# A change to a kernel

A Trainium2 kernel in Tile. Each change is traced through the code before it is run; then its result is given, and at the end why.

## The inputs

From the reference program:

~~~python
D_MODEL = 1024
BATCH = 1
SEQ = 256
DEPTH = 1
D_MIX = D_MODEL
D_CONV = D_MIX // 2
CONV_GROUPS = 8
D_GLA = D_MIX - D_CONV
GLA_HEADS = 4
HEAD_V = D_GLA // GLA_HEADS
HEAD_K = HEAD_V // 2
D_GLA_K = GLA_HEADS * HEAD_K
GATE_RANK = 16
GATE_NORMALIZER = 16.0
CHUNK = 64
D_FF = 2816
CONV_WIDTH = 3
EPS = 1e-6
SPLIT_SIZES = (D_CONV, D_CONV, D_CONV,
               D_GLA_K, D_GLA_K, D_GLA, D_GLA,
               GATE_RANK, GATE_RANK)
D_IN = sum(SPLIT_SIZES)
QBLK = 128
P_DIM = 256
MLA_HEADS = 8
Q_LORA = 256
KV_LORA = 128
NOPE_D = 64
ROPE_D = 32
V_D = 64
ROPE_THETA = 10000.0
ML_HEADS = 4
ML_HD = 128
ML_W = ML_HEADS * ML_HD
CONV_K = 4
MIX_W = MLA_HEADS * V_D + ML_W
IN_W = Q_LORA + KV_LORA + ROPE_D + ML_W + ML_W + ML_HEADS + ML_HEADS
N_GROUPS = 4
EXPERTS_PER_GROUP = 8
N_EXPERTS = N_GROUPS * EXPERTS_PER_GROUP
TOP_K = 2
D_EXPERT = 256
MOE_BLK = 128
_drawn_inputs = setup_inputs
def setup_inputs(seed=0):
    out = dict(first_inputs(seed))
    for name, value in second_inputs(seed + 1).items():
        if name != "x":
            out[name + "_2"] = value
    return out
def setup_inputs(seed=0):
    import zlib
    import numpy as np
    out = dict(_drawn_inputs(seed))
    spreads = {}
    factors = {'gate_bias_fwd': 2.871,
     'gate_bias_bwd': 2.804,
     'q_norm_g_2': 8.0,
     'kv_norm_g_2': 7.984,
     'conv_b_2': 3.882,
     'b_igate_2': 64.0,
     'mh_norm_g_2': 13.791,
     'ml_skip_2': 24.863,
     'b_router_group_2': 64.0,
     'b_router_expert_2': 42.057,
     'norm_ple_g_2': 64.0,
     'norm_ffn_g_2': 6.189}
    for name, (base, spread) in spreads.items():
        noise = np.random.default_rng([zlib.crc32(name.encode()), seed]).standard_normal(out[name].shape)
        drawn = base * np.exp(spread * noise) if base else spread * noise
        out[name] = jnp.asarray(drawn.astype(out[name].dtype))
    for name, factor in factors.items():
        out[name] = (out[name] * factor).astype(out[name].dtype)
    return out
~~~

## The kernel

This version passes the check below. Parts that the changes do not touch are left out, as marked.

~~~python
import math
from contextlib import ExitStack
import numpy as np
import concourse.bass as bass
import concourse.tile as tile
from concourse import mybir
FT = mybir.dt.float32
FR = mybir.dt.float32r
BF = mybir.dt.bfloat16
I32 = mybir.dt.int32
U32 = mybir.dt.uint32
AF = mybir.ActivationFunctionType
OP = mybir.AluOpType
AX = mybir.AxisListType
PSUM = bass.MemoryType.PSUM
T = 256
D = 1024
KT = 8
FF = 22
EPS = 1e-6
LAG = 2
COLS = {}
def _col_layout():
    at = 0
    for name, n in (("g_mix", 8), ("g_mix_post", 8), ("g_ffn", 8), ("g_ffn_post", 8), ("conv_a", 12),
                    ("gate_bias", 4), ("head_norm", 1), ("conv_ffn", 132), ("g_mix2", 8), ("g_q", 2),
                    ("g_kv", 1), ("conv_w", 16), ("conv_b", 4), ("mh_norm", 4), ("ml_skip", 4),
                    ("g_moe", 8), ("g_ple", 8), ("gate_if", 2), ("rope", 4), ("slot", 16)):
        COLS[name] = (at, n)
        at += n
    return at
NCOL = _col_layout()
class Act:
    SETS = {AF.Exp: "natural_log_exp_and_others", AF.Ln: "natural_log_exp_and_others", AF.Silu: "silu_and_others",
            AF.Tanh: "silu_and_others", AF.Sin: "silu_and_others"}
    def __init__(self, tc):
        self.tc, self.eng = tc, tc.nc.scalar
        self.dma_start = self.eng.dma_start
        self.now, self.users, self.load, self.block = None, [], None, None
    def order(self, later, earlier):
        self.tc.add_manual_dep(later, earlier.name, mybir.DependencyInfo(mybir.DependencyClass.NoSync,
                                                                         mybir.DependencyReason.DATA), reason="table set")
    def table(self, name):
        b = self.tc.nc.cur_bb
        if b is not self.block:
            self.block, self.users, self.load = b, [], None
        if name != self.now:
            ld = self.eng.preload_act_table_set(name).ins
            for u in self.users:
                self.order(ld, u)
            self.now, self.users, self.load = name, [], ld
    def activation(self, out, in_, func, **kw):
        name = self.SETS.get(func)
        if name:
            self.table(name)
        i = self.eng.activation(out, in_, func, **kw)
        if name:
            if self.load is not None:
                self.order(i.ins, self.load)
            self.users.append(i.ins)
        return i
class Kern:
    def __init__(self, ctx, tc, I, out, dump=None):
        self.ctx, self.tc, self.I, self.out, self.dump = ctx, tc, I, out, dump
        self.nc = tc.nc
        self.V, self.A, self.PE, self.SP, self.G = self.nc.vector, Act(tc), self.nc.tensor, self.nc.sync, self.nc.gpsimd
    def col(self, name, i=0, rows=slice(None)):
        at, n = COLS[name]
        return self.cols[rows, at + i:at + i + 1]
    def copy_r(self, out, in_, scale=1.0):
        self.A.activation(out, in_, AF.Copy, scale=scale)
    def split(self, hl, src, scale=None):
        if scale is None:
            self.A.activation(hl[:, 0], src, AF.Copy)
            self.V.tensor_tensor(hl[:, 1], src, hl[:, 0].bitcast(FT), op=OP.subtract)
        else:
            self.A.activation(hl[:, 0], src, AF.Copy, scale=scale)
            self.V.scalar_tensor_tensor(hl[:, 1], src, scale, hl[:, 0].bitcast(FT), op0=OP.mult, op1=OP.subtract)
    def mm3(self, ps, wH, wL, xH, xL, first, last):
        mm = self.PE.matmul
        mm(ps, wH, xH, start=first, stop=False, skip_group_check=True)
        mm(ps, wH, xL, start=False, stop=False, skip_group_check=True)
        mm(ps, wL, xH, start=False, stop=last, skip_group_check=True)
    def mm(self, ps, lhsT, rhs, first=True, last=True):
        self.PE.matmul(ps, lhsT, rhs, start=first, stop=last, skip_group_check=True)
    def rsqrt(self, out, src):
        self.A.activation(out, src, AF.Ln, bias=self.epsc[:, 0:1])
        self.A.activation(out, out, AF.Exp, scale=-0.5)
    def acc(self, name="acc"):
        return self.pp.tile([128, 512], FT, name=name, tag="acc", bufs=4)
    def bank(self, name="mm"):
        return self.pp.tile([128, 512], FT, name=name, tag="mm", bufs=4)
    def stream_init(self, raw, hl):
        self.raw_bufs, self.hl_bufs = raw, hl
        self.pages, self.where = [], []
        self.n_load = self.n_prep = self.n_take = 0
        self.raw_t, self.hl_t = {}, {}
    def stream_add(self, dram, n_units):
        for u in range(n_units):
            if u % 2 == 0:
                self.pages.append((dram[u // 2], min(2, n_units - u)))
            self.where.append((len(self.pages) - 1, u % 2))
    def _load(self):
        j = self.n_load
        if j < len(self.pages):
            src, n = self.pages[j]
            t = self.wring.tile([128, 2048], FT, name="raw", tag="raw", bufs=self.raw_bufs)
            self.SP.dma_start(t[:, 0:n * 1024], src[:, 0:n * 1024])
            self.raw_t[j] = t
            self.n_load += 1
    def _prep(self):
# ... lines 112 to 115 left out
        hl = self.wring.tile([128, 2, 1024], FR, name="hl", tag="hl", bufs=self.hl_bufs)
# ... lines 117 to 119 left out
        if i == self.pages[pg][1] - 1:
            del self.raw_t[pg]
            while self.n_load < min(len(self.pages), pg + 1 + self.raw_bufs):
                self._load()
    def take(self):
        u = self.n_take
        while self.n_prep <= u:
            self._prep()
        self.n_take += 1
        return self.hl_t.pop(u)
    def pump(self):
        while self.n_prep < min(self.n_take + self.hl_bufs - 1, len(self.where)):
            self._prep()
    def strips(self, extra=None, bank=None):
        bank = bank or self.bank
        ps = [bank(), bank()]
        for j in range(4):
            w = self.take().rearrange("p a (k n) -> p a k n", k=2)
            for k in range(2):
# ... lines 139 to 141 left out
                for s in range(4):
                    ms = slice(s * 128, (s + 1) * 128)
                    self.mm3(ps[s // 2][:, (s % 2) * T:(s % 2 + 1) * T], w[:, 0, k, ms], w[:, 1, k, ms],
                             self.xH[:, kt], self.xL[:, kt], kt == 0 and s % 2 == 0, kt == KT - 1)
            self.pump()
        return [p.rearrange("p (a t) -> p a t", a=2) for p in ps]
    def rows_product(self, acc, hls, acts, first, last):
        for b in range(4):
            for i, (hl, a) in enumerate(zip(hls, acts)):
                for s in range(2):
                    ms = slice((2 * b + s) * 128, (2 * b + s + 1) * 128)
                    self.mm3(acc[b][:, s * T:(s + 1) * T], hl[:, 0, ms], hl[:, 1, ms], a[:, 0], a[:, 1],
                             first and i == 0 and s == 0, last and i == len(hls) - 1)
    def run(self):
        tc, nc, ctx = self.tc, self.nc, self.ctx
        self.const = ctx.enter_context(tc.tile_pool(name="const", bufs=1))
        self.pp = ctx.enter_context(tc.tile_pool(name="psum", bufs=1, space=PSUM))
        self.wring_cm = tc.tile_pool(name="wring", bufs=1, side="right")
# ... lines 160 to 165 left out
        self.lp = ctx.enter_context(tc.tile_pool(name="long", bufs=1, reuse_waits="tile"))
        with tc.tile_pool(name="b1", bufs=1) as self.b1:
            bm_cm = tc.tile_pool(name="bm", bufs=1)
# ... lines 169 to 178 left out
    def consts(self):
        nc, V, A, G = self.nc, self.V, self.A, self.G
        c = self.const
        jp = self.bm.tile([128, 128], I32, name="jp")
        G.iota(jp, pattern=[[1, 128]], base=0, channel_multiplier=-1)
        self.ident = c.tile([128, 128], FT, name="ident")
        V.tensor_scalar(self.ident, jp, 0, None, op0=OP.is_equal)
        self.ident1 = self.bm.tile([128, 128], FT, name="ident1")
        V.tensor_scalar(self.ident1, self.ident, 1.0, None, op0=OP.add)
        self.upper = c.tile([128, 128], I32, name="upper")
        V.tensor_scalar(self.upper, jp, 0, None, op0=OP.is_gt)
        self.ones = c.tile([128, 128], FT, name="ones")
        G.memset(self.ones, 1.0)
        self.onesh = c.tile([128, 128], FT, name="onesh")
        G.memset(self.onesh, 1.0 / 128)
    def mixer(self, bm_cm):
        nc, V, A, G, PE, SP = self.nc, self.V, self.A, self.G, self.PE, self.SP
        I, b1, c, bm = self.I, self.b1, self.const, self.bm
        mm, mm3, col = self.mm, self.mm3, self.col
        self.cols = c.tile([128, NCOL], FT, name="cols")
        xT = self.xT = c.tile([128, KT, T], FT, name="xT", tag="c8")
        lr_raw = bm.tile([128, KT, 32], FT, name="lr_raw")
        gup = bm.tile([128, 512], FT, name="gup")
# ... lines 202 to 210 left out
        self.onesD = c.tile([128, 128], FT, name="onesD")
        G.memset(self.onesD, 1.0 / D)
        self.epsc = c.tile([128, 2], FT, name="epsc")
        G.memset(self.epsc[:, 0:1], EPS)
        G.memset(self.epsc[:, 1:2], 1.0)
        xHL = self.lp.tile([128, 2, KT, T], FR, name="xHL", tag="hlA")
        sq = b1.tile([128, KT, T], FT, name="sq", tag="w8", bufs=3)
        lrw = bm.tile([128, 2, KT, 32], FR, name="lrw")
# ... lines 219 to 231 left out
        rb = bm.tile([128, T], FT, name="rb")
        rb2 = bm.tile([128, T], FT, name="rb2")
        rb_b2 = rb[:, None, :].to_broadcast([128, 2, T])
        rb2_b2 = rb2[:, None, :].to_broadcast([128, 2, T])
        lrT = bm.tile([128, T], FT, name="lrT")
        V.memset(lrT, 0.0)
        p_lr = self.acc()
        def lr(kt):
            mm3(p_lr[0:32, 0:T], lrw[:, 0, kt], lrw[:, 1, kt], xH[:, kt], xL[:, kt], kt == 0, kt == KT - 1)
# ... lines 241 to 249 left out
        q = bm.tile([128, 2, T], FT, name="q")
        k = bm.tile([128, 2, T], FT, name="k")
# ... lines 252 to 254 left out
        mn = bm.tile([128, 4, T], FT, name="mn", tag="g4", bufs=6)
        e = bm.tile([128, 4, T], FT, name="e", tag="g4", bufs=6)
        cum = bm.tile([128, 4, 2, 128], FT, name="cum", tag="g4", bufs=6)
        cm = bm.tile([128, 4, 2, 128], FT, name="cm", tag="g4", bufs=6)
        ep = bm.tile([128, 4, T], FT, name="ep", tag="g4", bufs=6)
        en = bm.tile([128, 4, T], FT, name="en", tag="g4", bufs=6)
        fac = bm.tile([128, 4], FT, name="fac")
        qd = bm.tile([128, 2, 2, T], FT, name="qd", tag="m4", bufs=5)
        kd = bm.tile([128, 2, 2, T], FT, name="kd", tag="m4", bufs=5)
        for s in range(4):
            src = ppre[s // 2][:, (s % 2) * T:(s % 2 + 1) * T]
            A.activation(e[:, s], src, AF.Abs, bias=col("gate_bias", s))
            V.tensor_scalar(mn[:, s], src, col("gate_bias", s), 0.0, op0=OP.add, op1=OP.min)
        A.activation(e, e, AF.Exp, scale=-1.0)
        A.activation(e, e, AF.Ln, bias=self.epsc[:, 1:2])
# ... lines 270 to 301 left out
        rcol = bm.tile([128, 2], FT, name="rcol")
        v = bm.tile([128, 2, 512], FT, name="v", tag="m4", bufs=5)
# ... lines 304 to 307 left out
        at = bm.tile([128, 2, 2, 2, 128], FT, name="at")
# ... lines 309 to 320 left out
        ktok = bm.tile([128, 4, 128], FT, name="ktok")
# ... lines 322 to 328 left out
        sgo = bm.tile([128, 4, T], FT, name="sgo", tag="m4", bufs=5)
        for g, pg in enumerate(self.strips()):
            V.tensor_tensor(sgo[:, 2 * g:2 * g + 2], pg, rb_b2, op=OP.mult)
        st = bm.tile([128, 4, T], FT, name="st", tag="m4", bufs=5)
# ... lines 333 to 345 left out
        yHL = self.lp.tile([128, 2, KT, T], FR, name="yHL", tag="hlB")
        cvt = lambda n: bm.tile([128, 2, T], FT, name=n, tag="cv", bufs=5)
        def conv_out(i0, u, pb):
            a = cvt("ca")
            for i in range(2):
                A.activation(a[:, i], u[:, i], AF.Copy, scale=col("conv_a", 4 + i0 + i))
                V.scalar_tensor_tensor(a[:, i, 1:], u[:, i, :-1], col("conv_a", i0 + i), a[:, i, 1:], op0=OP.mult,
                                       op1=OP.add)
                V.scalar_tensor_tensor(a[:, i, :-1], u[:, i, 1:], col("conv_a", 8 + i0 + i), a[:, i, :-1], op0=OP.mult,
                                       op1=OP.add)
            V.tensor_tensor(a, a, rb_b2, op=OP.mult)
            V.tensor_tensor(a, pb, a, op=OP.mult)
            self.split(yHL[:, :, i0:i0 + 2], a)
# ... lines 359 to 364 left out
        osq = bm.tile([128, 4, T], FT, name="osq", tag="g4", bufs=6)
        ro = bm.tile([128, 4, T], FT, name="ro", tag="g4", bufs=6)
        ob = bm.tile([128, 4, T], FT, name="ob", tag="g4", bufs=6)
# ... lines 368 to 398 left out
        xHL = self.lp.tile([128, 2, KT, T], FR, name="xHL2", tag="hlA")
# ... lines 400 to 403 left out
    def boundary(self, acc, xT, g_post, g_next, xHL):
        V, A, b1, mm, col = self.V, self.A, self.b1, self.mm, self.col
        sq = b1.tile([128, KT, T], FT, name="sqy", tag="w8", bufs=3)
        y = b1.tile([128, KT, T], FT, name="yg", tag="w8", bufs=3)
# ... lines 408 to 415 left out
        r = b1.tile([128, T], FT, name="rp", tag="rp", bufs=2)
        self.rsqrt(r, ps[:, 0:T])
        rb = r[:, None].to_broadcast([128, 2, T])
        self.sq = b1.tile([128, KT, T], FT, name="sqx", tag="w8", bufs=3)
# ... lines 420 to 427 left out
    def norm_factor(self, out):
        ps = self.bank()
        for kt in range(KT):
            self.mm(ps[:, 0:T], self.onesD, self.sq[:, kt], kt == 0, kt == KT - 1)
        self.rsqrt(out, ps[:, 0:T])
    def feed_forward(self):
        V, A, b1, mm, col, tc = self.V, self.A, self.b1, self.mm, self.col, self.tc
        ff_cm = tc.tile_pool(name="ff", bufs=1, reuse_waits="tile")
        ff = ff_cm.__enter__()
        self.b2c_cm = tc.tile_pool(name="b2c", bufs=1, side="right", reuse_waits="tile")
        self.b2c = self.b2c_cm.__enter__()
        r2 = b1.tile([128, T], FT, name="rn", tag="rp", bufs=2)
        acc = [self.acc() for _ in range(4)]
        NG = FF // 2
        aHL = {}
        for n in range(NG + 1):
            if n < NG:
# ... lines 445 to 448 left out
                u = ff.tile([128, 4, T], FT, name="fu", tag="fu", bufs=2)
                w = ff.tile([128, 4, T], FT, name="fw", tag="fw", bufs=2)
# ... lines 451 to 463 left out
                aHL[n] = ff.tile([128, 2, 2, T], FR, name="aHL", tag="aHL", bufs=3)
                self.split(aHL[n], u[:, 2:4])
            if n:
                a = aHL.pop(n - 1)
                if n == NG:
                    self.rows_product(acc, [self.take(), self.take()], [a[:, :, 0], a[:, :, 1]], False, True)
                    self.pump()
                else:
                    for j in range(2):
                        self.rows_product(acc, [self.take()], [a[:, :, j]], n == 1 and j == 0, False)
                        self.pump()
            if n == 2:
# ... lines 476 to 478 left out
        self.r3 = self.b2c.tile([128, T], FT, name="r3")
        self.x2T = self.xT
        xHL = self.lp.tile([128, 2, KT, T], FR, name="x2HL", tag="hlA")
# ... lines 482 to 485 left out
    def bcast_rows(self, ap, n, rows=128):
        return bass.AP(tensor=ap.tensor, offset=ap.offset, ap=[[0, rows], [1, n]])
    def consts2(self, ff):
        V, A, G, SP, c, b2c, I, col = self.V, self.A, self.G, self.SP, self.const, self.b2c, self.I, self.col
        self.w_m = b2c.tile([128, 3, 4, 128], FT, name="w_m")
        SP.dma_start(self.w_m, I["w_m"])
        self.wr = c.tile([128, KT, 36], FT, name="wr")
        SP.dma_start(self.wr, I["w_r"])
        self.br = c.tile([128, 36], FT, name="br")
        SP.dma_start(self.br, self.bcast_rows(I["b_r"], 36))
        at = COLS["g_moe"][0]
        V.tensor_tensor(self.wr, self.wr, self.cols[:, at:at + KT, None].to_broadcast([128, KT, 36]), op=OP.mult)
        r = slice(64, 128)
        pi_ = ff.tile([128, T], I32, name="pos_i", tag="cv", bufs=3)
        G.dma_start(pi_[r], self.bcast_rows(I["pos"], T, 64))
        cs = self.cs = b2c.tile([128, T], FT, name="cs")
        G.memset(cs[0:64], 1.0)
        ang = ff.tile([128, T], FT, name="ang", tag="cv", bufs=3)
        kk = ff.tile([128, T], FT, name="kk", tag="cv", bufs=3)
# ... lines 505 to 509 left out
        for cc in (6.28125, 0.0019350051879882812, 3.0199159795074593e-07):
            V.scalar_tensor_tensor(ang[r], kk[r], -cc, ang[r], op0=OP.mult, op1=OP.add)
        V.tensor_scalar(ang[r], ang[r], col("rope", 2, r), 3.1415925, op0=OP.add, op1=OP.min)
        V.tensor_scalar(ang[r], ang[r], -3.1415925, None, op0=OP.max)
        A.activation(cs[r], ang[r], AF.Sin)
        V.tensor_scalar(cs[r], cs[r], col("rope", 3, r), None, op0=OP.mult)
        tri = self.tri = b2c.tile([128, 384], FT, name="tri")
# ... lines 517 to 520 left out
        sel = self.sel = b2c.tile([128, 4, 128], FT, name="sel")
# ... lines 522 to 524 left out
        rep = self.rep = b2c.tile([128, 64], FT, name="rep")
# ... lines 526 to 528 left out
        mrow = self.mrow = b2c.tile([128, 128], BF, name="mrow")
        mcol = self.mcol = b2c.tile([128, 2, 512], BF, name="mcol")
# ... lines 531 to 535 left out
        self.rows = b2c.tile([128, 3, T], FT, name="rows")
        G.memset(self.rows, 0.0)
    def block2(self):
        tc, nc, c = self.tc, self.nc, self.const
        V, A, G, PE, SP, I = self.V, self.A, self.G, self.PE, self.SP, self.I
        mm, mm3, col = self.mm, self.mm3, self.col
        lp = self.lp
        b2_cm = tc.tile_pool(name="b2", bufs=1, reuse_waits="tile")
# ... lines 544 to 547 left out
        rr = b2.tile([128, 2, T], FT, name="rr")
        cHL = b2.tile([128, 2, 3, T], FR, name="cHL")
        fz, iz, fe, bb, ur = [b2.tile([128, T], FT, name=n, tag="k1", bufs=5) for n in ("fz", "iz", "fe", "bb", "ur")]
        pHL = b2.tile([128, 2, 2, T], FR, name="pHL")
        xm = b2.tile([128, 4, T + 3], FT, name="xm")
        qT = b2.tile([128, 8, T], FT, name="qT")
        kT = b2.tile([128, 8, T], FT, name="kT")
        first_p = [b2.tile([128, 512], FT, name="p", tag="p", bufs=5)]
        first_pt = [b2.tile([128, 384], FT, name="pt", tag="pt", bufs=3)]
        va = b2.tile([128, 2, 512], FT, name="va")
        first_mx = [b2.tile([128, 2, 4], FT, name="mx", tag="mx", bufs=6)]
        pmi, pcq = self.strips()
        self.norm_factor(r3)
        cc = b2.tile([128, 3, T], FT, name="cc", tag="a4", bufs=2)
        csq = b2.tile([128, 3, T], FT, name="csq", tag="a4", bufs=2)
# ... lines 563 to 584 left out
        V.tensor_tensor(ur[64:128], ur[64:128], cs[64:128], op=OP.mult)
        V.tensor_scalar(fz[g], fz[g], col("gate_if", 1, g), 0.0, op0=OP.add, op1=OP.min)
        V.tensor_tensor_scan(out=bb[g], data0=fz[g], data1=fe[g], initial=0.0, op0=OP.add, op1=OP.subtract)
        V.scalar_tensor_tensor(rows[g, 0], iz[g], col("gate_if", 0, g), bb[g], op0=OP.add, op1=OP.subtract)
# ... lines 589 to 595 left out
        xc = b2.tile([128, 4, T], FT, name="xc")
        sz = b2.tile([128, 4, T], FT, name="sz")
# ... lines 598 to 635 left out
        yHL = lp.tile([128, 2, KT, T], FR, name="yHL2", tag="hlA")
        SC = 1.0 / math.sqrt(96)
        def soft(t, h0):
            n = 4 if t == 0 else 2
            ks = 128 * (t + 1)
            ps = self.bank()
# ... lines 642 to 645 left out
            mx = first_mx.pop() if first_mx else b2.tile([128, 2, 4], FT, name="mx", tag="mx", bufs=6)
            V.tensor_reduce(mx[:, 0, 0:n], pv, axis=AX.X, op=OP.max)
            V.tensor_scalar(mx[:, 0, 0:n], mx[:, 0, 0:n], -SC, None, op0=OP.mult)
            p = first_p.pop() if first_p else b2.tile([128, 512], FT, name="p", tag="p", bufs=5)
# ... lines 650 to 655 left out
        def attend(hp, p0, p1):
            po = self.acc()
            for s in range(2):
# ... lines 659 to 663 left out
                pt = first_pt.pop() if first_pt else b2.tile([128, 384], FT, name="pt", tag="pt", bufs=3)
                if s:
                    A.activation(pt, ps[:, 0:384], AF.Copy)
                else:
                    V.tensor_copy(pt, ps[:, 0:384])
                r = slice(64 * s, 64 * s + 64)
# ... lines 670 to 673 left out
        mq = b2.tile([128, 4, T], FT, name="mq", tag="a4", bufs=2)
        mk = b2.tile([128, 4, T], FT, name="mk", tag="a4", bufs=2)
        mv = b2.tile([128, 2, 4, 129], FT, name="mv")
        G.memset(mv[:, :, :, 128:129], 1.0)
        def ml_qk():
            for n, dst in ((0, mq), (1, mk)):
                for h in range(4):
                    if h % 2 == 0:
                        ps = self.bank()
                    mm(ps[:, (h % 2) * T:(h % 2 + 1) * T], w_m[:, n, h], xc[:, h])
                    if h % 2:
                        A.activation(dst[:, h - 1:h + 1], ps.rearrange("p (a t) -> p a t", a=2), AF.Copy)
            for h in range(4):
                V.tensor_scalar(xc[:, h], xc[:, h], col("ml_skip", h), None, op0=OP.mult)
        gc = b2.tile([128, 2, 2, 4], FT, name="gc")
        def ml_v():
            for t in range(2):
                ps = self.bank()
                for h in range(4):
                    mm(ps[:, h * 128:(h + 1) * 128], xm[:, h, 3 + t * 128:3 + (t + 1) * 128], w_m[:, 2, h])
                A.activation(mv[:, t, :, 0:128], ps.rearrange("p (h e) -> p h e", h=4), AF.Copy)
            pco = self.bank()
            for n, r in ((0, 0), (1, 2)):
                for t in range(2):
                    PE.transpose(pco[:, (2 * n + t) * 128:(2 * n + t + 1) * 128], rows[:, r, t * 128:(t + 1) * 128],
                                 self.ident)
            V.tensor_copy(gc.rearrange("p n t h -> p (n t) h"), pco.rearrange("p (a k) -> p a k", a=4)[:, :, 32:36])
        ams = {}
        def ml_scores(h):
# ... lines 703 to 707 left out
            w = b2.tile([128, 384], FT, name="mw", tag="mw", bufs=2)
# ... lines 709 to 712 left out
            am = ams[h] = b2.tile([128, 384], FT, name="am", tag="am", bufs=3)
            V.scalar_tensor_tensor(am, ps[:, 0:384], 128.0 ** -0.5, w, op0=OP.mult, op1=OP.mult)
        def ml_out(hp):
            pn = [self.bank(), self.bank()]
            dn = b2.tile([128, 4], FT, name="dn", tag="dn", bufs=2)
            st = b2.tile([128, 4, 6], FT, name="bst", tag="bst", bufs=2)
            mv_ = b2.tile([128, 4, 2], FT, name="bmv", tag="bmv", bufs=2)
            vr = b2.tile([128, 4], FT, name="vr", tag="vr", bufs=2)
            hn = b2.tile([128, 2, 2, 128], FT, name="hn", tag="hn", bufs=2)
            for t in range(2):
                for i in range(2):
                    h = 2 * hp + i
                    am = ams[h]
                    parts = [(am[:, 0:128], 0)] if t == 0 else [(am[:, 128:T], 0), (am[:, T:384], 1)]
                    for j, (a, s) in enumerate(parts):
                        mm(pn[t][:, i * 129:(i + 1) * 129], a, mv[:, s, h], j == 0, j == len(parts) - 1)
# ... lines 729 to 752 left out
            o = b2.tile([128, 2, T], FT, name="mo", tag="mo")
# ... lines 754 to 776 left out
        p3 = soft(0, 4)
        attend(1, p0, p2)
        p4, p5 = soft(1, 4), soft(1, 6)
        ml_v()
        ml_scores(0)
        attend(2, p3, p4)
        ml_scores(1)
        attend(3, p3, p5)
        ml_out(0)
        ml_scores(2)
        ml_scores(3)
        ml_out(1)
        b2_cm.__exit__(None, None, None)
        self.ring = self.ctx.enter_context(tc.tile_pool(name="ring", bufs=1, reuse_waits="tile"))
        self.load_pages(1 + self.NR)
        acc = [[self.acc() for n in range(2)] for t in range(2)]
        for t in range(2):
            for kt in range(KT):
                mm(acc[t][kt // 4][:, (kt % 4) * 128:(kt % 4 + 1) * 128], x2T[:, kt, t * 128:(t + 1) * 128], self.ident,
                   kt % 4 == 0, False)
        for kts in [(kt,) for kt in range(5)] + [(5, 6, 7)]:
            hls = [self.take() for _ in kts]
            for t in range(2):
                ts = slice(t * 128, (t + 1) * 128)
                for n in range(2):
                    ns = slice(n * 512, (n + 1) * 512)
                    for hl, kt in zip(hls, kts):
                        mm3(acc[t][n], yHL[:, 0, kt, ts], yHL[:, 1, kt, ts], hl[:, 0, ns], hl[:, 1, ns], False,
                            kt == KT - 1)
            self.pump()
        self.x3_ps = acc
        self.b2c_cm.__exit__(None, None, None)
        self.wring_cm.__exit__(None, None, None)
        if self.dump == "x3":
            x3 = c.tile([128, 2, D], FT, name="x3", tag="c8")
            for t in range(2):
                for n in range(2):
                    V.tensor_copy(x3[:, t, n * 512:(n + 1) * 512], acc[t][n])
            SP.dma_start(self.out, x3)
            return
        self.moe()
    NR, NX = 11, 4
    def page_init(self):
        self.n_page = 0
        self.page2 = self.lp.tile([128, 2, 2048], FT, name="pg2", tag="hlB")
        self.pl = self.page2[:, 0].rearrange("p (t n) -> p t n", t=2)
        self.pT = self.page2[:, 0, 1536:].rearrange("p (k t) -> p k t", k=2)
        self.SP.dma_start(self.pT, self.I["pT"])
        self.todo = [(2 * g + e, j) for g in range(16) for j in range(3) for e in range(2)]
        self.epages = {}
    def page(self, src, dt=FT):
        j = self.n_page % (2 + self.NR + self.NX)
        self.n_page += 1
        if j == 0:
            if dt != FT:
                return self.page(src, dt)
            t = self.page2[:, 1]
        elif j < 1 + self.NR:
            t = self.ring.tile([128, 2048], dt, name="pg", tag=f"pg{j}")
        elif j < 1 + self.NR + self.NX:
            t = self.mp.tile([128, 2048], dt, name="px", tag=f"px{j}")
        else:
            t = self.const.tile([128, 2048], dt, name="pc", tag="c8")
        if src is not None:
            self.SP.dma_start(t, src)
        return t
    def load_pages(self, n):
        while self.todo and self.n_page < n:
            e, j = self.todo.pop(0)
            self.epages[e, j] = self.page(self.I["we"][3 * e + j])
    def rsqrt_col(self, pool, out, x, n):
        V = self.V
        yi = pool.tile([128, n], I32, name="rs_i", tag="rs_i", bufs=2)
        t = pool.tile([128, n], FT, name="rs_t", tag="rs_t", bufs=2)
        V.tensor_scalar(yi, x.bitcast(I32), 1, None, op0=OP.logical_shift_right)
        V.tensor_scalar(yi, yi, -1, 0x5f3759df, op0=OP.mult, op1=OP.add)
        y = yi.bitcast(FT)
        for i in range(3):
            V.tensor_tensor(t, y, y, op=OP.mult)
            V.scalar_tensor_tensor(t, t, -0.5, x, op0=OP.mult, op1=OP.mult)
            V.scalar_tensor_tensor(out, t, 1.5, y, op0=OP.add, op1=OP.mult)
            y = out
    def moe(self):
        tc, nc, c, lp = self.tc, self.nc, self.const, self.lp
        V, A, G, PE, SP, I = self.V, self.A, self.G, self.PE, self.SP, self.I
        mm, mm3, col = self.mm, self.mm3, self.col
        ctx = self.ctx
        mp = self.mp = ctx.enter_context(tc.tile_pool(name="moe", bufs=1, side="right", reuse_waits="tile"))
        pages, load_pages = self.epages, self.load_pages
        load_pages(1 + self.NR + self.NX)
        ic = mp.tile([128, T], FT, name="ic")
        G.iota(ic.rearrange("p (e r) -> p e r", e=4), pattern=[[256, 4], [1, 64]], base=0, channel_multiplier=0,
               allow_small_or_imprecise_dtypes=True)
        ie = mp.tile([128, 32], FT, name="ie")
        G.iota(ie, pattern=[[256, 32]], base=0, channel_multiplier=0, allow_small_or_imprecise_dtypes=True)
        ig = mp.tile([128, 8], FT, name="ig")
        G.iota(ig, pattern=[[1024, 8]], base=0, channel_multiplier=0, allow_small_or_imprecise_dtypes=True)
        rev = mp.tile([128, 32], FT, name="rev")
        G.iota(rev, pattern=[[-1, 32]], base=32, channel_multiplier=0, allow_small_or_imprecise_dtypes=True)
        upb = mp.tile([128, 128], BF, name="upb")
        V.tensor_copy(upb, self.upper)
        onb = mp.tile([128, 128], BF, name="onb")
        V.memset(onb, 1.0)
        x3 = c.tile([128, 2, D], FT, name="x3", tag="c8")
        hr = lp.tile([128, 2, 2, D], FR, name="hr", tag="hlA")
        ss = mp.tile([128, 4], FT, name="ss")
        xt = mp.tile([128, 2, KT, 128], FT, name="x3T", tag="xg", bufs=2)
        lg = mp.tile([128, 2, 36], FT, name="lg")
        rt = [mp.tile([128, 10], FT, name="rt", tag=f"rt{t}") for t in range(2)]
        oh = mp.tile([128, 2, 2, 32], FT, name="oh")
        pk = mp.tile([128, 2, 32], BF, name="pk")
        r4 = mp.tile([128, 2], FT, name="r4")
        for t in range(2):
            for n in range(2):
# ... lines 891 to 893 left out
                sqj = mp.tile([128, 512], FT, name="sqj", tag="gh", bufs=2)
# ... lines 895 to 916 left out
        cw = mp.tile([128, 5, 2], FT, name="cw")
        rk = mp.tile([128, 2, 32], FT, name="rk")
        V.tensor_tensor(rk, prk[:, 0:64].rearrange("p (t e) -> p t e", t=2), ie[:, None].to_broadcast([128, 2, 32]),
                        op=OP.add)
        jo = mp.tile([128, 2, 2, 32], FT, name="jo")
# ... lines 922 to 935 left out
        mxi = mp.tile([128, 1], I32, name="mxi")
        V.tensor_reduce(rt[0][:, 0:1], pmx[:, 0:32], axis=AX.X, op=OP.max)
        V.tensor_copy(mxi, rt[0][:, 0:1])
        cg = mp.tile([128, 2, 2, 8], FT, name="cg")
        load_pages(2 + self.NR + self.NX)
        identR = c.tile([128, 128], FR, name="identR", tag="upper")
        V.tensor_copy(identR, self.ident)
# ... lines 943 to 945 left out
        def gather_prep(b):
            gh = mp.tile([128, 2, T], FR, name="gh", tag="gh", bufs=2)
            for t in range(2):
                c0, c1 = (cg[:, n, t, b:b + 1] if b else cw[:, n, t:t + 1] for n in range(2))
                V.tensor_scalar(gh[:, t], ic, c0, None, op0=OP.is_equal)
                V.scalar_tensor_tensor(gh[:, t], ic, c1, gh[:, t].bitcast(FT), op0=OP.is_equal, op1=OP.add)
            xgs[b] = (gh, mp.tile([128, KT, T], FT, name="xg", tag="xg", bufs=2))
        def gather(b, k2):
            gh, xg = xgs[b]
            ps = self.bank()
            for k in range(2):
                kt = 2 * k2 + k
                ks = slice(kt * 128, (kt + 1) * 128)
                for t in range(2):
                    for s in range(2):
                        mm(ps[:, k * T:(k + 1) * T], hr[:, s, t, ks], gh[:, t], t + s == 0, t + s == 2)
                if k:
                    A.activation(xg[:, kt], ps[:, k * T:(k + 1) * T], AF.Copy, scale=col("g_moe", kt))
                else:
                    V.tensor_scalar(xg[:, kt], ps[:, k * T:(k + 1) * T], col("g_moe", kt), None, op0=OP.mult)
        def scatter_prep(g):
            gt = mp.tile([128, T], FR, name="gt", tag="gt", bufs=2)
            ws = mp.tile([128, 4], FT, name="wsl", tag="wsl", bufs=3)
            pid = col("slot", g)
            V.tensor_scalar(gt, rowb[:, 0], pid, None, op0=OP.is_equal)
            V.scalar_tensor_tensor(gt, rowb[:, 1], pid, gt.bitcast(FT), op0=OP.is_equal, op1=OP.add)
            jk = mp.tile([128, T], FT, name="jk", tag="jkk")
            for n in range(2):
                V.scalar_tensor_tensor(jk, rowb[:, n], pid, rowb[:, 2 + n], op0=OP.is_equal, op1=OP.mult,
                                       accum_out=ws[:, n:n + 1])
            V.tensor_tensor(ws[:, 2:3], ws[:, 0:1], ws[:, 1:2], op=OP.add)
            V.scalar_tensor_tensor(jk, gt.bitcast(FT), 1.0, rowb[:, 4], op0=OP.mult, op1=OP.mult, accum_out=ws[:, 3:4])
            gts[g] = (gt, ws[:, 2:3], ws[:, 3:4])
        ys = {}
        def up(g):
            xg = xgs[g // 2][1]
            ps = self.bank()
            for kt in range(KT):
                for e in range(2):
                    w = pages[2 * g + e, kt // 4].rearrange("p (k n) -> p k n", k=4)
                    s0 = (g % 2) * 128 + 64 * e
                    mm(ps[64 * e:64 * e + 64], xg[:, kt, s0:s0 + 64], w[:, kt % 4], kt == 0, kt == KT - 1)
            return ps
        def glu(g, ps):
            a = mp.tile([128, T], FT, name="ea", tag="ea")
            A.activation(a, ps[:, 0:T], AF.Silu, scale=gts[g][2])
            V.scalar_tensor_tensor(a, ps[:, T:2 * T], gts[g][2], a, op0=OP.mult, op1=OP.mult)
            return a
        def act_t(a):
            ps = self.bank()
            for f in range(2):
                PE.transpose(ps[:, f * 128:(f + 1) * 128], a[:, f * 128:(f + 1) * 128], self.ident)
            at = mp.tile([128, 2, 128], FT, name="eat", tag="eat")
            V.tensor_copy(at, ps[:, 0:T].rearrange("p (f s) -> p f s", f=2))
            return at
        def down(g, at):
            gt, ws = gts[g][:2]
            yh = mp.tile([128, 2, D], FR, name="yh", tag="yh", bufs=1)
            for n in range(2):
                ps = self.bank()
                ns = slice(n * 512, (n + 1) * 512)
                for f in range(2):
                    for e in range(2):
                        w = pages[2 * g + e, 2].rearrange("p (f n) -> p f n", f=2)
                        mm(ps[64 * e:64 * e + 64], at[:, f, 64 * e:64 * e + 64], w[:, f, ns], f == 0, f == 1)
                A.activation(yh[:, 0, ns], ps, AF.Copy, scale=ws)
                V.scalar_tensor_tensor(yh[:, 1, ns], ps, ws, yh[:, 0, ns].bitcast(FT), op0=OP.mult, op1=OP.subtract)
            ys[g] = yh
        def scatter(g):
            gt, yh = gts.pop(g)[0], ys.pop(g)
            for t in range(2):
                for n in range(2):
                    for s in range(2):
                        mm(acc[t][n], gt[:, t * 128:(t + 1) * 128], yh[:, s, n * 512:(n + 1) * 512], False,
                           g == 15 and s == 1)
        gather_prep(0)
        for k2 in range(4):
            gather(0, k2)
        V.tensor_tensor(cg, cw[:, 0:2, :, None].to_broadcast([128, 2, 2, 8]),
                        ig[:, None, None].to_broadcast([128, 2, 2, 8]), op=OP.subtract)
        pu = up(0)
        rowb = mp.tile([128, 5, T], FT, name="rowb", tag="rowb")
        dg = mp.tile([128, 2, 5, 128], FT, name="dg", tag="yh")
        pr = [self.bank(), self.bank()]
        for t in range(2):
            V.tensor_tensor(dg[:, t], self.ident[:, None].to_broadcast([128, 5, 128]),
                            cw[:, :, t, None].to_broadcast([128, 5, 128]), op=OP.mult)
            mm(pr[0], self.ones, dg[:, t, 0:4].rearrange("p n k -> p (n k)"))
            A.activation(rowb[:, 0:4, t * 128:(t + 1) * 128], pr[0].rearrange("p (n k) -> p n k", n=4), AF.Copy)
            if t == 0:
                pr[0] = self.bank()
            mm(pr[1][:, t * 128:(t + 1) * 128], self.ones, dg[:, t, 4])
        A.activation(rowb[:, 4], pr[1][:, 0:T], AF.Copy)
        for t in range(2):
            for n in range(2):
                for s in range(2):
                    mm(acc[t][n], identR, hr[:, s, t, n * 512:(n + 1) * 512], s == 0, False)
        scatter_prep(0)
        for g in range(16):
            b = g // 2 + 1
            if g % 2 == 0 and b < 8:
                gather_prep(b)
            a = glu(g, up(g) if g else pu)
            if g and g != 12:
                scatter(g - 1)
            if b < 8:
                gather(b, 2 * (g % 2))
            at = act_t(a)
            if b < 8:
                gather(b, 2 * (g % 2) + 1)
            down(g, at)
            if g == 11:
                scatter(11)
                self.overflow(acc, hr, cw, rowb, mxi)
            if g < 15:
                scatter_prep(g + 1)
            load_pages(6 * g + 6 + 2 + self.NR + self.NX + (3 if g >= 11 else 0))
        wpg = [self.page(I["wpg"][j]) for j in range(4)]
        scatter(15)
        self.tail(acc, wpg)
    def route(self, t, lg, rt, oh, pk, rev):
        V, mp = self.V, self.mp
        gl = lg[:, 32:36]
        eq = mp.tile([128, 36], FT, name="eq", tag="eq", bufs=2)
        lm = mp.tile([128, 32], FT, name="lm", tag="lm", bufs=2)
        V.tensor_reduce(rt[:, 0:1], gl, axis=AX.X, op=OP.max)
        V.scalar_tensor_tensor(eq[:, 32:36], gl, rt[:, 0:1], rev[:, 0:4], op0=OP.is_equal, op1=OP.mult)
        V.tensor_reduce(rt[:, 9:10], eq[:, 32:36], axis=AX.X, op=OP.max)
        V.tensor_scalar(eq[:, 32:36], eq[:, 32:36], rt[:, 9:10], 1.0, op0=OP.is_equal, op1=OP.subtract)
        V.scalar_tensor_tensor(lm.rearrange("p (g e) -> p g e", g=4), eq[:, 32:36, None].to_broadcast([128, 4, 8]), 1e30,
                               lg[:, 0:32].rearrange("p (g e) -> p g e", g=4), op0=OP.mult, op1=OP.add)
        for n in range(2):
            m = rt[:, 1 + n:2 + n]
            V.tensor_reduce(m, lm, axis=AX.X, op=OP.max)
            V.scalar_tensor_tensor(eq[:, 0:32], lm, m, rev, op0=OP.is_equal, op1=OP.mult)
            V.tensor_reduce(rt[:, 9:10], eq[:, 0:32], axis=AX.X, op=OP.max)
            V.tensor_scalar(oh[:, n], eq[:, 0:32], rt[:, 9:10], None, op0=OP.is_equal)
            if n == 0:
                V.scalar_tensor_tensor(lm, oh[:, 0], -3e30, lm, op0=OP.mult, op1=OP.add)
        V.tensor_tensor(pk, oh[:, 0], oh[:, 1], op=OP.add)
        V.tensor_tensor(rt[:, 3:4], rt[:, 2:3], rt[:, 1:2], op=OP.subtract)
        V.tensor_scalar(rt[:, 4:8], gl, rt[:, 0:1], None, op0=OP.subtract)
    def overflow(self, acc, hr, cw, rowb, mxi):
        tc, nc, mp = self.tc, self.nc, self.mp
        V, A, G, PE, SP, I = self.V, self.A, self.G, self.PE, self.SP, self.I
        mm, col = self.mm, self.col
        NS = 96
        most = nc.values_load(mxi[0:1, 0:1], min_val=0, max_val=T)
        pg = [self.page(None) for _ in range(3)]
        with tc.If(most > 64):
            ids = self.const.tile([128, 2 * NS + 2], FT, name="ids", tag="wr")
            G.iota(ids[:, 0:2 * NS], pattern=[[1, 2 * NS]], base=64, channel_multiplier=0,
                   allow_small_or_imprecise_dtypes=True)
            G.iota(ids[:, 2 * NS:], pattern=[[NS, 2]], base=64, channel_multiplier=1, allow_small_or_imprecise_dtypes=True)
            with tc.For_i(0, 32, 1) as e:
                for j in range(3):
                    SP.dma_start(pg[j], I["we"][bass.ds(e * 3 + j, 1)].rearrange("o p n -> p (o n)"))
                gh = mp.tile([128, 2, 2 * NS], FR, name="gho", tag="gh", bufs=2)
                for t in range(2):
                    V.tensor_scalar(gh[:, t], ids[:, 0:2 * NS], cw[:, 0, t:t + 1], None, op0=OP.is_equal)
                    V.scalar_tensor_tensor(gh[:, t], ids[:, 0:2 * NS], cw[:, 1, t:t + 1], gh[:, t].bitcast(FT),
                                           op0=OP.is_equal, op1=OP.add)
                xg = mp.tile([128, KT, 2 * NS], FT, name="xgo", tag="xg", bufs=2)
                for kt in range(KT):
                    ps = self.bank()
# ... lines 1111 to 1115 left out
                for q in range(2):
# ... lines 1117 to 1120 left out
                    gt = mp.tile([128, T], FR, name="gto", tag="gt", bufs=2)
                    jk = mp.tile([128, T], FT, name="jko", tag="jkk")
                    ws = mp.tile([128, 4], FT, name="wso", tag="wsl", bufs=3)
# ... lines 1124 to 1132 left out
                    a = mp.tile([128, T], FT, name="eao", tag="ea")
# ... lines 1134 to 1138 left out
                    at = mp.tile([128, 2, NS], FT, name="eato", tag="eat")
                    V.tensor_copy(at, pt[:, 0:2 * NS].rearrange("p (f s) -> p f s", f=2))
                    yh = mp.tile([128, 2, D], FR, name="yho", tag="yh", bufs=1)
# ... lines 1142 to 1156 left out
    def tail(self, acc, wpg):
        lp, mp = self.lp, self.mp
        V, A, PE, SP, I = self.V, self.A, self.PE, self.SP, self.I
        gf = mp.tile([128, D], FT, name="gf", tag="xg", bufs=2)
        SP.dma_start(gf, self.bcast_rows(I["g_final"], D))
        hls = []
        for kt in range(KT):
            hl = self.page(None, FR).rearrange("p (a n) -> p a n", a=2)
            self.split(hl, wpg[kt // 2][:, (kt % 2) * 1024:(kt % 2 + 1) * 1024], self.col("g_ple", kt))
            hls.append(hl)
        x4 = self.page(None).rearrange("p (t n) -> p t n", t=2)
        if self.dump == "x4":
            for t in range(2):
                for n in range(2):
                    V.tensor_copy(x4[:, t, n * 512:(n + 1) * 512], acc[t][n])
            SP.dma_start(self.out, x4)
            return
        xHL = lp.tile([128, 2, 2, KT * 128], FR, name="x4HL", tag="hlA")
        sqj = mp.tile([128, 512], FT, name="sqk", tag="gh", bufs=2)
        ss = mp.tile([128, 4], FT, name="ss5")
        r5 = mp.tile([128, 2], FT, name="r5")
        for t in range(2):
            for n in range(2):
                ns = slice(n * 512, (n + 1) * 512)
                V.tensor_copy(x4[:, t, ns], acc[t][n])
                A.activation(sqj, acc[t][n], AF.Square, accum_out=ss[:, 2 * t + n:2 * t + n + 1])
                ps = self.bank()
                for k in range(4):
                    kt = 4 * n + k
                    PE.transpose(ps[:, k * 128:(k + 1) * 128], x4[:, t, kt * 128:(kt + 1) * 128], self.ident)
                self.split(xHL[:, :, t, ns], ps)
            s1 = ss[:, 2 * t:2 * t + 1]
            V.tensor_tensor(s1, s1, ss[:, 2 * t + 1:2 * t + 2], op=OP.add)
            V.tensor_scalar(s1, s1, 4.0 / D, 4 * EPS, op0=OP.mult, op1=OP.add)
            self.rsqrt_col(mp, r5[:, t:t + 1], s1, 1)
        out = mp.tile([128, 2, D], FT, name="fo", tag="yh")
        s6 = mp.tile([128, 4], FT, name="s6")
        r6 = mp.tile([128, 2], FT, name="r6")
        for t in range(2):
            for n in range(2):
                ns = slice(n * 512, (n + 1) * 512)
                ps = self.bank()
                for kt in range(KT):
                    ks = slice(kt * 128, (kt + 1) * 128)
                    self.mm3(ps, xHL[:, 0, t, ks], xHL[:, 1, t, ks], hls[kt][:, 0, ns], hls[kt][:, 1, ns], kt == 0,
                             kt == KT - 1)
                th = mp.tile([128, 512], FT, name="th", tag="gh", bufs=2)
                A.activation(th, ps, AF.Tanh, scale=r5[:, t:t + 1])
                V.scalar_tensor_tensor(th, th, 1.0, self.pl[:, t, ns], op0=OP.add, op1=OP.mult)
                V.tensor_tensor(x4[:, t, ns], x4[:, t, ns], th, op=OP.add)
                A.activation(th, x4[:, t, ns], AF.Square, accum_out=s6[:, 2 * t + n:2 * t + n + 1])
            s1 = s6[:, 2 * t:2 * t + 1]
            V.tensor_tensor(s1, s1, s6[:, 2 * t + 1:2 * t + 2], op=OP.add)
            V.tensor_scalar(s1, s1, 1.0 / D, EPS, op0=OP.mult, op1=OP.add)
            self.rsqrt_col(mp, r6[:, t:t + 1], s1, 1)
            for n in range(2):
                ns = slice(n * 512, (n + 1) * 512)
                V.scalar_tensor_tensor(out[:, t, ns], x4[:, t, ns], r6[:, t:t + 1], gf[:, ns], op0=OP.mult, op1=OP.mult)
                SP.dma_start(self.out[:, t, ns], out[:, t, ns])
def _strip(w, cols):
    k = w.shape[0] // 128
    return w[:, cols].reshape(k, 128, -1).transpose(1, 0, 2)
def _unit(a):
    return np.ascontiguousarray(a).reshape(128, 1024)
def _pages(units):
    assert len(units) % 2 == 0
    u = np.stack(units).reshape(len(units) // 2, 2, 128, 1024).transpose(0, 2, 1, 3)
    return np.ascontiguousarray(u).reshape(len(units) // 2, 128, 2048)
def layout(x):
    f = np.float32
    g = {k: np.asarray(v) for k, v in x.items()}
    A = {}
    A["xT"] = np.ascontiguousarray(g["x"][0].T.reshape(8, 128, T).transpose(1, 0, 2))
    cols = np.zeros((128, NCOL), f)
    def put(name, a):
        at, n = COLS[name]
        a = np.asarray(a, f)
        cols[:a.shape[1], at:at + n] = a.reshape(n, -1).T
# ... lines 1235 to 1251 left out
    at = COLS["gate_if"][0]
    cols[32:36, at] = g["b_igate_2"][0]
    cols[32:36, at + 1] = g["b_fgate_2"][0]
    at = COLS["rope"][0]
    inv = (f(1) / np.power(f(10000.0), np.arange(0, 32, 2, dtype=f) / f(32))).astype(f)
    cols[64:128, at] = np.tile(inv, 4)
# ... lines 1258 to 1262 left out
    at = COLS["slot"][0]
# ... lines 1264 to 1269 left out
    A["w_lr"] = np.ascontiguousarray(_strip(w_in, ar(3072, 3104)))
    up = np.zeros((32, 512), f)
    up[0:16, 0:256] = g["gate_up_fwd"][0]
    up[16:32, 256:512] = g["gate_up_bwd"][0]
    A["gate_up"] = up
    units = []
    def four(w, starts):
        c4 = _strip(w, np.concatenate([ar(at, at + 128) for at in starts]))
        units.extend(_unit(c4[:, 2 * j:2 * j + 2]) for j in range(4))
# ... lines 1279 to 1332 left out
def kernel(**inputs):
# ... lines 1334 to 1337 left out
    aps = {k: nc.dram_tensor("in_" + k, a.shape, mybir.dt.from_np(a.dtype), kind="ExternalInput").ap()
           for k, a in arrays.items()}
    out = nc.dram_tensor("out", (128, 2, D), FT, kind="ExternalOutput").ap()
# ... lines 1341 to 1347 left out
~~~

## The check

Each version is built for the chip and then run in the instruction-level simulator with its race detector on. The run must end, and the outputs must be finite and agree with the reference within bounds. A version can fail by a data race, a semaphore race, a deadlock, NaN or inf, wrong values, a read of memory that it has not written, or a refusal by the build. The simulator fills memory that was never written with NaN and refuses most reads of bytes that still belong to an earlier tile. Tile gives a tile its slot at its first write; tiles of one tag take their slots in the order in which the code first writes them, while other ready work may be reordered; a deadlock over slots is found when the kernel is built.

## Change 1, to the kernel above

~~~diff
--- before.py
+++ after.py
@@ -822,7 +822,10 @@
         self.pl = self.page2[:, 0].rearrange("p (t n) -> p t n", t=2)
         self.pT = self.page2[:, 0, 1536:].rearrange("p (k t) -> p k t", k=2)
         self.SP.dma_start(self.pT, self.I["pT"])
-        self.todo = [(2 * g + e, j) for g in range(16) for j in range(3) for e in range(2)]
+        self.todo = []
+        for g in range(17):
+            self.todo += [(2 * g + e, j) for j in range(2) for e in range(2) if g < 16]
+            self.todo += [(2 * g - 2 + e, 2) for e in range(2) if g]
         self.epages = {}
     def page(self, src, dt=FT):
         j = self.n_page % (2 + self.NR + self.NX)
@@ -1045,21 +1048,26 @@
             b = g // 2 + 1
             if g % 2 == 0 and b < 8:
                 gather_prep(b)
-            a = glu(g, up(g) if g else pu)
+            a = glu(g, pu)
             if g and g != 12:
                 scatter(g - 1)
             if b < 8:
                 gather(b, 2 * (g % 2))
-            at = act_t(a)
-            if b < 8:
                 gather(b, 2 * (g % 2) + 1)
+            if g:
+                at = act_t(a)
+            if g < 15 and g != 11:
+                pu = up(g + 1)
+            if g == 0:
+                at = act_t(a)
             down(g, at)
             if g == 11:
                 scatter(11)
                 self.overflow(acc, hr, cw, rowb, mxi)
+                pu = up(12)
             if g < 15:
                 scatter_prep(g + 1)
-            load_pages(6 * g + 6 + 2 + self.NR + self.NX + (3 if g >= 11 else 0))
+            load_pages(min(96, 6 * g + 10) + 2 + self.NR + self.NX + (3 if g >= 11 else 0))
         wpg = [self.page(I["wpg"][j]) for j in range(4)]
         scatter(15)
         self.tail(acc, wpg)
~~~

### Trace

1. The diff, hunk by hunk.
 - `page_init`: `self.todo` is reordered. Block g holds four `up` pages of g (j 0 and 1) and then two `down` pages (j 2) of g-1. It touches the order of DMAs into page2[:,1], pg1..pg11, px12..px15 and c8.
 - Loop body: `glu(g, pu)`. `up(g + 1)` moves into iteration g, and both `gather` calls precede `act_t`. It touches tag mm (4 banks), xg, ea, eat.
 - `g == 11`: `pu = up(12)` is placed after `self.overflow(...)`.
 - `load_pages`: the limit becomes min(96, 6g+10) + 17, plus 3 from g = 11 on.

2. Is every page still listed once? g = 0 gives 4 entries, g = 1..15 give 6 each, and g = 16 gives 2: 4 + 90 + 2 = 96. Block g >= 1 starts at 4 + 6(g-1): four for `up(g)`, then two for `down(g-1)`. The keys `(2 * g - 2 + e, 2)` match `pages[2 * g + e, 2]` in `down`. All 96 keys are there.

3. Are pages loaded before they are read? Before the loop 17 pages exist, 0 to 16. `up(0)` reads 0..3, `up(1)` 4..7, `down(0)` 8 and 9. The end of g = 0 loads up to a count of 27, while g = 1 reads up to 15. In a middle trip, the end of g = 5 gives 40 + 17 = 57, and g = 6 reads through index 45. In the last trip `down(15)` needs 94 and 95; the end of g = 14 asks for 94 + 17 + 3 = 114, so the list is exhausted. The dictionary lookups succeed.

4. Is the slot being refilled already read? Slot j is n mod 17, so page n takes the place of page n-17. After iteration g the reads cover `up(g+1)` and `down(g)`, which is 6g+10 pages, and the limit is that count plus 17. End of g = 0: page 26 replaces page 9, read by `down(0)`. Up to g = 10 the balance is exact.

5. Is `pu` sound across the iteration? `glu(g, pu)` reads the bank at the start of iteration g. `up(g + 1)` needs all of its xg: for odd g it reads `xgs[g//2 + 1]`, whose k2 = 2 and 3 are gathered in the two calls just above it; for even g it reads `xgs[g//2]`, already complete. At g = 0, `act_t(a)` follows `up(1)`, and `at` exists before `down`. For g = 15 there is no `up`. Between `pu` and its `glu` only the two `down` banks are taken in ordinary trips, within four. `gts[g][2]` is made by `scatter_prep(g)` one trip earlier. These close on the printed lines.

6. The g = 11 trip: which pages does the overflow take? The end of g = 10 asks for min(96, 70) + 17 = 87, so n_page is 87 and pages 0..86 are loaded. `pg = [self.page(None) for _ in range(3)]` then takes n = 87, 88, 89, with slots 2, 3, 4: tags pg2, pg3, pg4 of the ring. Their predecessors are pages 70, 71, 72. Block 12 starts at 4 + 66 = 70, so these are (24,0), (25,0), (24,1): pages that `up(12)` reads.
 For the version before, the limit at g = 10 was 83 and the overflow took 83..85, replacing 66..68. Those were pages of g = 11, read by `up(11)` and `down(11)` before the call. The balance there was different.

7. Is a later reader of the old tile always fatal? At g = 11 the old limit was 72 + 17 + 3 = 92, so pages 89..91 replaced 72..74, which `up(12)` read only in the next trip. That passed, because an ordinary DMA can be held back until the readers finish: a tile gets its slot at first write. So a late reader alone proves nothing. The question is whether the first write of pages 87..89 can wait behind `up(12)`.

8. Where is that first write? It is `SP.dma_start(pg[j], I["we"][...])`, inside `with tc.If(most > 64)` and `with tc.For_i(0, 32, 1)`. Everything in an If is scheduled as one unit and does not interleave with instructions outside. So the whole If needs slots pg2..pg4, each with bufs=1 and still held by pages 70..72. Their release depends on all their accessors, and the accessors are the matmuls of `pu = up(12)`, written after the call.

9. Could `up(12)` be moved ahead of the If? Its xg (b = 6) is complete after g = 11, so its data are ready. But `up(12)` begins with `ps = self.bank()`, tag mm. The overflow body also takes banks (`ps = self.bank()` in its kt loop) inside the If, before `up(12)` in the code. Tiles of one tag are first written in code order, so `up(12)`'s bank cannot be first written before the overflow's. The overflow's banks are written only within the If. This makes a cycle: the If waits for pages 70..72 to be released, their release waits for `up(12)`, and `up(12)` waits for the If's banks. It does not depend on whether `most` exceeds 64, since slots are assigned when the kernel is built. Part of overflow's body is left out, but the DMA and bank lines are printed.

10. The remaining places. At g = 11 the limit 76 + 20 = 96 loads n = 90..95, replacing 73..78. Pages 76..78 are read by `up(13)` in the next trip, and these are ordinary DMAs that can wait as in step 7. Slot 0 is a view of page2, not a pool tile: page 85 replaces 68, read by `down(10)`; n = 102 is wpg[3], replacing n = 85, todo 85, read by `up(14)`. No new fault is found there. All matmul operands keep their memories and dtypes.

11. Weighing. The reorder, the lookahead and the limits agree except at the overflow, where three scratch pages land on weights that `up(12)` still needs. The old tiles keep their slots until read, so the likely failure is not an overwrite but a wait that cannot end, certain on every schedule and met at the build. The forecast is a deadlock over slots pg2..pg4.

Verdict before the run: it deadlocks (chance of passing: 4 in 100).

### Result

The version deadlocked.

~~~text
DeadlockException: Deadlock detected!
Tile pg_6014 (needed by I-6017, BassTileConditionalBlock from kernel.py::1103) is waiting for a slot of tag 'pg2' of pool 'ring' (bufs=1); all of that tag's slots are held by pg_5742.
Tile pg_6207 (needed by I-6208, InstDMACopy from kernel.py::844) is waiting for a slot of tag 'pg5' of pool 'ring' (bufs=1); all of that tag's slots are held by pg_5748.
Tile pg_6213 (needed by I-6214, InstDMACopy from kernel.py::844) is waiting for a slot of tag 'pg8' of pool 'ring' (bufs=1); all of that tag's slots are held by pg_5833.
Tile pg_6215 (needed by I-6216, InstDMACopy from kernel.py::844) is waiting for a slot of tag 'pg9' of pool 'ring' (bufs=1); all of that tag's slots are held by pg_5835.
Tile pg_6217 (needed by I-6218, InstDMACopy from kernel.py::844) is waiting for a slot of tag 'pg10' of pool 'ring' (bufs=1); all of that tag's slots are held by pg_5837.
Tile pg_6296 (needed by I-6297, InstDMACopy from kernel.py::844) is waiting for a slot of tag 'pg11' of pool 'ring' (bufs=1); all of that tag's slots are held by pg_5839.
Tile px_6298 (needed by I-6299, InstDMACopy from kernel.py::844) is waiting for a slot of tag 'px12' of pool 'moe' (bufs=1); all of that tag's slots are held by px_5841.
Tile px_6300 (needed by I-6301, InstDMACopy from kernel.py::844) is waiting for a slot of tag 'px13' of pool 'moe' (bufs=1); all of that tag's slots are held by px_5928.
Tile px_6469 (needed by I-6470, InstDMACopy from kernel.py::844) is waiting for a slot of tag 'px14' of pool 'moe' (bufs=1); all of that tag's slots are held by px_5930.
Tile px_6471 (needed by I-6472, InstDMACopy from kernel.py::844) is waiting for a slot of tag 'px15' of pool 'moe' (bufs=1); all of that tag's slots are held by px_5932.
Tile pc_6473 (needed by I-6474, InstDMACopy from kernel.py::844) is waiting for a slot of tag 'c8' of pool 'const' (bufs=1); all of that tag's slots are held by pc_5934.
[cut]
~~~

## Trying a fix

Steps 6 to 9 found it: the conditional block needs pg_6014 in 'pg2', held by pg_5742, page 70, awaiting `up(12)`. The message is cut. The repair gives overflow pages already read: stopping at 84 after g = 10 makes it replace 67, 68, 69.

~~~diff
--- before.py
+++ after.py
@@ -1068,5 +1068,5 @@
             if g < 15:
                 scatter_prep(g + 1)
-            load_pages(min(96, 6 * g + 10) + 2 + self.NR + self.NX + (3 if g >= 11 else 0))
+            load_pages(min(96, 6 * g + 10) + 2 + self.NR + self.NX + (3 if g >= 11 else -3 if g == 10 else 0))
         wpg = [self.page(I["wpg"][j]) for j in range(4)]
         scatter(15)
~~~

Pages 67, 68 and 69 are read by `up(11)` and `down(10)` in trip 10, so the block can start. Its scratch lies in c8, page2 and pg1; `up(12)` stays behind it. Later counts remain 96, then 99 in all. Pages 93 to 95 wait for `up(13)`, whose weights are resident, so no cycle follows. A fault in the reordered banks, hidden by the first, is the remaining risk. Chance of passing: 88 in 100.

The patched version passed the check.

The run confirms the arithmetic in the simulator, not on a chip. The patch cures the fault and gives up a little lookahead: pages 84 to 86 of `todo` are requested after `overflow` instead of before it. `pu = up(12)` ahead of the call would leave a bank held across the If, whose body also takes `mm` banks; no run tested that. The forecast's "99 in all" counts pages before `wpg`.

## Why change 1 failed

A conditional block is scheduled as one unit, so every slot that it takes over from a tile outside it must be released by instructions that can run before it. First writes within a tag keep code order, and the block takes `mm` banks, so a reader that takes a later `mm` bank cannot go ahead of the block. In the kernel before, pages 66 to 68 were read by `up(11)`, ahead of the call.

On a chip. The build stops while the instructions are being ordered, so no program exists and nothing reaches a chip.

The trace in hindsight. The forecast was right. Steps 6 to 9 decided it, and the run of the patched version agrees with the page count in step 6: with three pages fewer before the call, the block gets its slots.

One false statement, in step 6: pages 66..68 of the version before are "read by `up(11)` and `down(11)`". There block 11 starts at 66, so they are (22,0), (23,0) and (22,1), read by `up(11)` alone. The conclusion is unaffected.

The bank link in step 9 follows from the printed `ps = self.bank()` in `overflow` and the order of first writes within a tag; the printed message does not show it. Step 10 rightly let pages 93 to 95 wait: the patched version still loads them over 76 to 78 before `up(13)` is written, and it passed.

To carry over. When a prefetch order or a lookahead changes in a rotating page ring, recompute which pages are displaced by scratch tiles first written inside an If, and check that every reader of those pages can run before the If. A reader written after the If cannot when it needs the If's results or takes a tile of a tag that the If also first writes.
